# A change to a kernel

A Trainium2 kernel in raw Bass. Each change is traced through the code before it is run; then its result is given, and at the end why.

## The inputs

From the reference program:

~~~python
D_MODEL = 1024
BATCH = 1
SEQ = 512
DEPTH = 2
HEAD_DIM = 64
N_HEADS = D_MODEL // HEAD_DIM
N_MIXERS = 4
GROUP_HEADS = N_HEADS // N_MIXERS
GROUP_WIDTH = GROUP_HEADS * HEAD_DIM
D_FF = 4 * D_MODEL
NORM_EPS = 1e-6
Q_BLOCK = 128
NEG_INF = -1e30
FORCE = 1e30
TINY = 1e-30
N_BUCKETS = 32
MAX_DISTANCE = 128
N_BIAS_HEADS = 3 * GROUP_HEADS
MOBA_BLOCK = 256
MOBA_TOPK = 3
MOBA_Q_CHUNK = 64
NSA_KV_DIM = HEAD_DIM
CMP_LEN = 32
CMP_STRIDE = 16
CMP_HIDDEN = 256
SLC_LEN = 64
SLC_TOPN = 4
WINDOW = 512
DIFF_HALF = HEAD_DIM // 2
SPLIT_SIZES = ((GROUP_WIDTH,) * 3
               + (GROUP_WIDTH,) * 3
               + (GROUP_WIDTH,)
               + (NSA_KV_DIM,) * 6
               + (3 * GROUP_HEADS,)
               + (GROUP_WIDTH,) * 3)
D_IN = sum(SPLIT_SIZES)
D_FF_2 = 2816
D_POOL = 256
POOL_WINDOWS = (2, 4, 8, 16)
POOL_GROUP = D_POOL // len(POOL_WINDOWS)
D_CONV = 256
CONV_WIDTH = 3
NA_HEADS = 8
NA_HEAD_DIM = 64
D_NA = NA_HEADS * NA_HEAD_DIM
def setup_inputs(seed=0):
    out = dict(first_inputs(seed))
    for name, value in second_inputs(seed + 1).items():
        if name != "x":
            out[name + "_2"] = value
    return out
def setup_inputs(seed=0):
    import zlib
    import numpy as np
    out = dict(_drawn_inputs(seed))
    spreads = {}
    factors = {'cmp_pos_k': 23.094,
     'cmp_pos_v': 3.044,
     'diff_lambda': 15.2,
     'pool_scale_2': 3.249,
     'rpb_2': 64.0}
    for name, (base, spread) in spreads.items():
        noise = np.random.default_rng([zlib.crc32(name.encode()), seed]).standard_normal(out[name].shape)
        drawn = base * np.exp(spread * noise) if base else spread * noise
        out[name] = jnp.asarray(drawn.astype(out[name].dtype))
    for name, factor in factors.items():
        out[name] = (out[name] * factor).astype(out[name].dtype)
    return out
~~~

## The kernel

This version passes the check below. Parts that the changes do not touch are left out, as marked.

~~~python
import math
from collections import namedtuple
from contextlib import ExitStack
import numpy as np
import concourse.bass as bass
from concourse import mybir
ALU = mybir.AluOpType
ACT = mybir.ActivationFunctionType
AX = mybir.AxisListType
F32 = mybir.dt.float32
F32R = mybir.dt.float32r
P = 128
DEPTH = 2
SEQ = 512
D_MODEL = 1024
NT = SEQ // P
NC = D_MODEL // P
HEAD = 64
HEADS = 4
GROUP = HEADS * HEAD
PAIRS = HEADS // 2
# ... lines 22 to 26 left out
NEG = -1e30
N_BUCKETS, MAX_DISTANCE = 32, 128
CMP_LEN, CMP_STRIDE, CMP_HIDDEN = 32, 16, 256
N_CMP = (SEQ - CMP_LEN) // CMP_STRIDE + 1
CMP_PAD = 32
SLC_LEN, SLC_TOPN = 64, 4
N_SLC = SEQ // SLC_LEN
DIFF_HALF = HEAD // 2
# ... lines 35 to 38 left out
NA_HEADS, NA_PAIRS = 8, 4
NA_COLS = 16
RPB_W = 2 * NA_COLS - 1
RPB_H = 2 * GRID_H - 1
RPB_PAD = 32
# ... lines 44 to 49 stand in the diff
assert GRID_W == NT * NA_COLS and NA_COLS * GRID_H == P
PART = 8
PARTS1 = D_FF // P // PART
# ... lines 53 to 55 left out
BLOCKS_AT = 12 * SEQ
# ... lines 57 to 90 left out
NA_UNITS = NA_PAIRS * NT
# ... lines 92 to 96 left out
NA_AT = {name: n for n, name in enumerate(NA_ORDER)}
assert len(NA_ORDER) == NA_PIECES
STATS = 8
A_ORDER = ("c s w g p0 p1 C0 C1 v0 C2 C3 q0 C4 C5 k0 C6 C7 v1 "
           "q1 k1 v2 q2 k2 v3 q3 k3 v4 q4 k4 v5 q5 k5").split()
A_AT = {name: n for n, name in enumerate(A_ORDER)}
A_BANK = {name: n for n, name in enumerate(name for name in A_ORDER if name[0] != "C")}
# ... lines 104 to 110 stand in the diff
N_UNITS = len(UNITS)
N_STEPS = N_UNITS + 3
STAGES_A = 8
# ... lines 114 to 119 stand in the diff
    if u < STICKS.start:
        return u % RING
    if u in STICKS:
        return 1 + (u - STICKS.start) % (RING - 1)
    return (0, 3, 1, 2)[(u - STICKS.stop) % RING]
SLOT_OF = [ring_slot(u) for u in range(N_UNITS)]
HELD_BY = [max([v for v in range(u) if SLOT_OF[v] == SLOT_OF[u]], default=None) for u in range(N_UNITS)]
# ... lines 127 to 131 left out
OUT_A, OUT_B = 5, 3
# ... lines 133 to 142 left out
    at, out = 0, {}
# ... lines 144 to 147 left out
CONST, CONST_W = columns(ident=P, ones=P, neg_rows=12, head_ones=P, strict=SEQ, cover=N_SLC, past=NT * N_SLC,
# ... lines 149 to 152 left out
def emit(nc, x_in, weights, const_in, bucket_in, par1_in, par2_in, table_in, rpb_in, out):
    with ExitStack() as ctx:
        def sb(name, shape, dtype=F32):
            return ctx.enter_context(nc.sbuf_tensor(name, shape, dtype))
        def sem(name):
            return ctx.enter_context(nc.semaphore(name))
# ... lines 159 to 172 left out
        with ExitStack() as hidden_ctx:
            hidH = hidden_ctx.enter_context(nc.sbuf_tensor("hidH", [P, PART, SEQ], F32R))
            hidL = hidden_ctx.enter_context(nc.sbuf_tensor("hidL", [P, PART, SEQ], F32R))
        with ExitStack() as blocks_ctx:
            blocks_ctx.enter_context(nc.sbuf_tensor("below_blocks", [P, BLOCKS_AT], F32))
            blkH = blocks_ctx.enter_context(nc.sbuf_tensor("blkH", [P, CMP_LEN + 1, HEAD], F32R))
            blkL = blocks_ctx.enter_context(nc.sbuf_tensor("blkL", [P, CMP_LEN + 1, HEAD], F32R))
        with ExitStack() as scaled_ctx:
            scaled_ctx.enter_context(nc.sbuf_tensor("below_scaled", [P, 16 * SEQ], F32))
            scaledL = scaled_ctx.enter_context(nc.sbuf_tensor("scaledL", [P, NC, SEQ], F32R))
# ... lines 183 to 188 stand in the diff
            return par1[:, PAR1[name][0]:PAR1[name][1]]
        def p2(name):
            return par2[:, PAR2[name][0]:PAR2[name][1]]
# ... lines 192 to 194 left out
        def cut(n):
            place[0] += n
            assert place[0] <= 32 * SEQ
            return big[:, place[0] - n:place[0]]
        qT, kT, vT = cut(SEQ), cut(SEQ), cut(SEQ)
# ... lines 200 to 206 stand in the diff
        sel_bias = cut(2 * SEQ).rearrange("p (b s) -> p b s", b=2)
        blocks = sel_bias[:, :, :].rearrange("p b s -> p (b s)").rearrange("p (l n) -> p l n", l=CMP_LEN)
        one_row = sel_bias[:, 0, :]
        vs_nat = cut(SEQ).rearrange("p (t d) -> p t d", t=NT)
        vw_nat = cut(SEQ).rearrange("p (t d) -> p t d", t=NT)
        raw_size = NA_HEADS * GRID_H * NA_REACH
        assert raw_at + raw_size == place[0]
        rpb_raw = big[:, raw_at:raw_at + raw_size].rearrange("p (h r k) -> p h r k", h=NA_HEADS, r=GRID_H)
        pair_bias = cut(2 * NA_BIAS).rearrange("p (h k) -> p h k", h=2)
        cuts = (0, GRID_H * NA_REACH, GRID_H * (NA_REACH + NA_EDGE), NA_BIAS)
# ... lines 217 to 224 stand in the diff
            return a.rearrange("p (t d) -> p t d", t=NT)
        cores = [(qT, kT, v_nat), (side[:, 6, :], side[:, 7, :], v_nat_odd),
                 (mixT[:, 6, :], mixT[:, 7, :], by_tile(side[:, 0, :])),
                 (mixT[:, 2, :], mixT[:, 3, :], by_tile(side[:, 3, :])),
                 (side[:, 4, :], side[:, 5, :], vw_nat), (qT, kT, vs_nat)]
        stage_bias = [pair_bias[:, :, 0:SEQ], mixT[:, 0:2, :], None, None,
                      side[:, 1:3, :], pair_bias[:, :, 0:SEQ], side[:, 1:3, :], pair_bias[:, :, 0:SEQ]]
        t5_nsa = mixT[:, 0:4, :]
        logits = [score, pair_bias[:, :, 0:SEQ]]
        def logits_of(u):
            return logits[(u - FIRST[2]) % 2]
        def na_qkv(pair):
            if pair % 2 == 0:
                return qT, kT, v_nat
# ... lines 239 to 246 stand in the diff
        chunk_squares = space[:, 28:30, :]
        stat = rows[:, 1, :]
        square_sum, variance = space[:, 30, :], space[:, 31, :]
# ... lines 250 to 259 left out
        kc_diag = bit(2 * CMP_PAD)
# ... lines 261 to 263 left out
        cmax, csum = bit(NT * HEADS), bit(NT * HEADS)
        eps_norm, eps_ln, one_col = bit(1), bit(1), bit(1)
        lam_prod = bit(2 * DIFF_HALF)
        gx = bit(4 * CMP_PAD).rearrange("p (g n) -> p g n", g=4)
# ... lines 268 to 279 stand in the diff
            return ctx.enter_context(nc.psum_tensor(name, [P, SEQ], F32))
        acc = [bank("acc0"), bank("acc1")]
        scp = [bank("score0"), bank("score1")]
        trp = [bank("trans0"), bank("trans1")]
        outp, spare = bank("outp"), bank("spare")
# ... lines 285 to 302 left out
        x_turned, vec_ready, vec_copied, tab_set = (sem("x_turned"), sem("vec_ready"), sem("vec_copied"),
                                                            sem("tab_set"))
        scaled_hi, scaled_lo, out_done = sem("scaled_hi"), sem("scaled_lo"), sem("out_done")
        squared, summed, rstd_ready = sem("squared"), sem("summed"), sem("rstd_ready")
# ... lines 307 to 312 left out
        v_turned, v_copied = sem("v_turned"), sem("v_copied")
        bias_loaded = [None if a is None else sem(f"bias_loaded{n}") for n, a in enumerate(stage_bias)]
        bias_ready = sem("bias_ready")
        scores_ready, biased, exped, normed = sem("scores_ready"), sem("biased"), sem("exped"), sem("normed")
        sel_done, sel_ready = sem("sel_done"), sem("sel_ready")
        transposed, pt_ready, pv_done = sem("transposed"), sem("pt_ready"), sem("pv_done")
# ... lines 319 to 331 left out
        pair_read = sem("pair_read")
# ... lines 333 to 337 left out
        def settle(eng, *waits):
            waits = [(s, eng.compute_val(value)) for s, value in waits]
            eng.wait_ge(const_loaded, 16)
            for s, value in waits:
# ... lines 342 to 346 left out
        out_banks = [acc + trp, [spare, outp, scp[1], scp[0]]]
        def out_rows(half, t):
            return big[:, (2 * t + half) * SEQ:(2 * t + half + 1) * SEQ]
        def x_bank(t, half):
# ... lines 351 to 356 stand in the diff
        def _(sp):
            first = CONST["neg_rows"][1]
            sp.dma_start(const[:, 0:first], const_in[:, 0:first]).then_inc(const_loaded, 16)
            def piece(offset, width, slot, split):
                if split is not None:
                    sp.wait_ge(split_done, split)
                sp.dma_start(wraw[:, slot, 0:width], bass.AP(weights.tensor, offset, [[width, P], [1, width]])
# ... lines 364 to 370 left out
            sp.dma_start(const[:, first:], const_in[:, first:]).then_inc(const_rest, 16)
            def spread(head, heads):
                sp.dma_start(bias_scratch[head:head + heads],
                             bias_rows[head:head + heads].unsqueeze(1).to_broadcast([heads, P, SEQ + P])
                             ).then_inc(bias_stored[head // HEADS], 16)
# ... lines 376 to 400 left out
            for s in range(SLOTS - 1):
                last = DEPTH * (ROUNDS1 * SLOTS * size + layer_size)
                piece(last + s * size, PIECE, s, (ROUND_B2 + DEPTH * ROUNDS2 - 1) * SLOTS + s + 1)
            for half, t, copied in [(0, t, (out_copied[0], t + 1)) for t in range(NT)] + [
# ... lines 405 to 407 left out
                cols = slice(half * SEQ, (half + 1) * SEQ)
                sp.dma_start(out[t * P:(t + 1) * P, cols], out_rows(half, t)).then_inc(stored, 16)
            sp.wait_ge(stored, 2 * NT * 16)
        @block.tensor
        def _(pe):
# ... lines 413 to 448 left out
            def centred_group(d, rounds, gp, n, hi, lo, m):
# ... lines 450 to 464 left out
                pe.matmul(accum, share[:, :], centre[:, :], start=False, stop=True).then_inc(pieces_done, 1)
# ... lines 466 to 469 left out
            def norm(n, last, rnd):
# ... lines 471 to 473 left out
                pe.wait_ge(last_squared, last)
# ... lines 475 to 490 left out
            def half_of(a, hh):
                return a[HEAD * hh:HEAD * (hh + 1)]
            def q_tile(hh, t, q=qT):
                return half_of(q, hh)[:, t * P:(t + 1) * P]
            def v_head(hh, v=v_nat):
                return lambda j: v[:, j, HEAD * hh:HEAD * (hh + 1)]
# ... lines 497 to 500 left out
            def attention(layer):
# ... lines 502 to 522 left out
                def turn_values(core):
                    pe.wait_ge(v_ready, layer * 6 + (core + 1))
                    if core > 0:
                        pe.wait_ge(v_copied, layer * 6 + core)
# ... lines 527 to 605 left out
                def scores(u):
                    x = UNITS[u]
                    width = tiles_of(x)
# ... lines 609 to 614 left out
                    for b in range(2):
                        if u >= 1:
                            pe.wait_ge(biased, at + (2 * u + b - 1))
                        if x.kind == "nsa":
                            q, k, rows_of = side[:, 4 + x.pair, :], side[:, 1 + x.part, :], slice(HEAD * b, HEAD * (b + 1))
                        else:
                            q, k, _ = cores[x.stage - 2]
                            first = HEAD * x.part + DIFF_HALF * b if x.kind == "diff" else HEAD * b
# ... lines 623 to 625 left out
                def turn(u):
                    x = UNITS[u]
                    if u == 0:
                        pe.wait_ge(pc_copied, layer * 2 + 2)
                    else:
                        pe.wait_ge(pt_ready, at + 2 * u)
                    for b in range(1 if x.kind == "diff" else 2):
                        pe.wait_ge(normed, at + (2 * u + 2 if x.kind == "diff" else 2 * u + b + 1))
                        for j in range(x.t + 1):
                            mm = pe.transpose(trp[b][:, j * P:(j + 1) * P],
# ... lines 636 to 668 stand in the diff
                        block = first_block + n
                        index = R_ATT * SLOTS + first_piece + block // NC
                        if block % NC == 0 or n == 0:
# ... lines 672 to 674 left out
                        w = slice(block % NC * P, (block % NC + 1) * P)
# ... lines 676 to 686 left out
                for i in range(N_STEPS):
                    if i < N_UNITS:
                        scores(i)
                    thirds, halves = THIRD_STEP.count(i), HALF_STEP.count(i)
                    if thirds > 0:
# ... lines 692 to 698 stand in the diff
                    for _ in range(halves if thirds else halves - 1):
                        next(outs)
                    if 2 <= i < N_UNITS + 2:
# ... lines 702 to 705 left out
                    for pair in range(PAIRS):
                        if i == LAST[4 + pair] + 5:
                            pe.wait_ge(v_copied, layer * 6 + 6)
                            pe.wait_ge(df_sq, layer * PAIRS + pair + 1)
# ... lines 710 to 729 left out
            def na_turn_values(layer, pair):
                pe.wait_ge(v_ready, layer * NA_PAIRS + (DEPTH * 6 + pair + 1))
# ... lines 732 to 734 left out
            def neighbourhood(layer):
                mb = layer * (2 * NA_UNITS) + DEPTH * MAPS1
                nb = layer * (2 * NA_UNITS) + DEPTH * NORMS1
                tb = layer * (2 * NA_UNITS) + DEPTH * TRS1
                gp = layer * GPS2 + (GP_B2 + GP_NA)
                def scores(u):
                    pair, t = u // NT, u % NT
                    q, kk, _ = na_qkv(pair)
                    k0, n = NA_TILES[t]
# ... lines 744 to 746 left out
                    for hh in range(2):
                        if u >= 1:
                            pe.wait_ge(biased, mb + (2 * u + hh - 1))
                        pe.matmul(scp[hh][:, 0:n * P], q_tile(hh, t, q), half_of(kk, hh)[:, k0 * P:(k0 + n) * P],
                                  start=True, stop=True).then_inc(scores_ready, 1)
                def turn(u):
                    n = NA_TILES[u % NT][1]
                    for hh in range(2):
                        pe.wait_ge(normed, nb + (2 * u + hh + 1))
                        if u >= 1:
                            pe.wait_ge(pt_ready, tb + (2 * u + hh - 1))
                        for j in range(n):
# ... lines 759 to 779 stand in the diff
                first_groups(layer * SPLITS2 + SPLIT_B2, layer * ROUNDS2 + (ROUND_B2 + ROUND_NA), gp, acc + [outp])
                na_turn_values(layer, 0)
                fill = fills()
                for i in range(NA_STEPS):
# ... lines 784 to 791 stand in the diff
                    if i % NT == 2 and i // NT + 1 < NA_PAIRS:
                        na_turn_values(layer, i // NT + 1)
                    next(fill, None)
                for i in range(2):
                    settle(pe, (pooled, layer * 2 + i + 1))
                    for g in range(2):
                        mm = pe.matmul(half_of(scp[i], g)[:, :], half_of(p2("pool_w"), g)[:, i * HEAD:(i + 1) * HEAD],
                                       half_of(side[:, i, :], g), start=True, stop=True)
# ... lines 800 to 894 left out
        def _(act):
            def copy(to, src, scale=1.0):
                return act.activation(to, src, ACT.Copy, scale=scale)
# ... lines 898 to 901 left out
            def op_high(src, k, n=None):
                if n is not None:
                    act.wait_ge(op_raw, n * NC + k + 1)
                copy(opH[:, k, :], src[:, k, :]).then_inc(op_hi, 1)
# ... lines 906 to 911 left out
            def centred_squares(m, gp):
                act.wait_ge(centre_summed, m + 1)
                copy(centre[:, :], scp[0][:, :], -1.0 / P).then_inc(centre_ready, 1)
# ... lines 915 to 942 left out
            def load_stage_bias(stage):
                first = {0: HEADS, 4: 2 * HEADS, 6: 0}[stage // 2 * 2]
                load_t5(stage_bias[stage], first + stage % 2 * 2, 2, bias_loaded[stage])
            def attention(layer):
                at = layer * MAPS1
                done = layer * (ROUNDS1 * SLOTS)
                def high_for(n):
# ... lines 950 to 952 left out
                    copy(wH[:, slot, :], wraw[:, slot, :]).then_inc(high_done, 1)
                def out_of(name):
# ... lines 955 to 969 left out
                    copy(to, src[:, :], scale).then_inc(evacuated[m % 2], 1)
                    if name[0] == "v":
                        act.drain().then_inc(v_ready, 1)
                def values_by_key(core):
                    act.wait_ge(v_turned, layer * 6 + (core + 1))
                    copy(flat2(cores[core][2]), spare[:, :]).then_inc(v_copied, 1)
# ... lines 976 to 982 left out
                for i, to, src in ((1, vs_nat, trp[0]), (2, vw_nat, trp[1])):
                    act.wait_ge(ns_turned, layer * 3 + i)
                    copy(flat2(to), src[:, :])
                    copy(side[HEAD:P, i, :], side[0:HEAD, i, :]).then_inc(ns_keys, 1)
# ... lines 987 to 997 left out
                copy(rows[0:HEAD, 1, 0:CMP_HIDDEN], scp[0][0:HEAD, 0:CMP_HIDDEN]).then_inc(hid_out, 1)
# ... lines 999 to 1030 left out
                copy(pcT, trp[1][:, :]).then_inc(pc_copied, 1)
                act.wait_ge(imp_ready, layer + 1)
                act.wait_ge(pc_turned, layer * 2 + 2)
                copy(pcT, trp[0][:, :]).then_inc(pc_copied, 1)
# ... lines 1035 to 1037 left out
                def exponential(u):
                    x, pb = UNITS[u], 2 * SLOT_OF[u]
                    width = tiles_of(x)
                    if x.kind == "stick":
                        act.wait_ge(transposed, at + 2 * (HELD_BY[u] + 1))
                        act.wait_ge(biased, at + (2 * u + 2))
# ... lines 1044 to 1050 left out
                    for b in range(2):
                        m = (2 * u + b) % STATS
                        act.wait_ge(biased, at + (2 * u + b + 1))
                        a = ring[:, pb + b, 0:width]
# ... lines 1055 to 1057 left out
                def stick_weights(u):
                    x, pb = UNITS[u], 2 * SLOT_OF[u]
                    t = ring[:, pb:pb + 2, 0:tiles_of(x)]
                    act.wait_ge(sb_arg, layer * (PAIRS * NT) + (u - FIRST[2] + 1))
# ... lines 1062 to 1073 stand in the diff
                        act.wait_ge(pieces_done, done + R_ATT * SLOTS)
                    if k in (6, 7):
                        act.wait_ge(df_done, layer * PAIRS + (k - 5))
                    else:
                        act.wait_ge(stage_read, layer * STAGES_A + (CHUNK.index(k) + 1))
                    copy(opH[:, k, :], mixT[:, k, :]).then_inc(mix_hi, 1)
                for i in range(N_STEPS):
                    if i < N_UNITS:
# ... lines 1082 to 1093 left out
                    for stage, step in ((4, 17), (5, 25), (6, 33), (7, 41)):
                        if i == step:
                            act.wait_ge(bias_stored[2 if stage < 6 else 0], 16 * HEADS)
# ... lines 1097 to 1100 left out
                    for pair in range(PAIRS):
# ... lines 1102 to 1104 left out
                        if i == LAST[4 + pair] + 6:
                            act.wait_ge(df_sum, layer * PAIRS + pair + 1)
# ... lines 1107 to 1129 left out
            def neighbourhood(layer):
                mb = layer * (2 * NA_UNITS) + DEPTH * MAPS1
                tb = layer * (2 * NA_UNITS) + DEPTH * TRS1
                def out_of(n):
# ... lines 1134 to 1141 left out
                    elif name[0] == "k":
                        copy(kk.rearrange("p (c r) -> p r c", r=GRID_H), by_row).then_inc(done, 1)
                    elif name[0] == "v":
                        copy(vT.rearrange("p (c r) -> p r c", r=GRID_H), by_row).then_inc(done, 1)
                        act.drain().then_inc(v_ready, 1)
                    else:
                        copy(side[:, int(name[1]), :], src).then_inc(done, 1)
                def values_by_key(pair):
                    act.wait_ge(v_turned, layer * NA_PAIRS + (DEPTH * 6 + pair + 1))
                    copy(flat2(na_qkv(pair)[2]), spare[:, :]).then_inc(v_copied, 1)
                def exponential(u):
                    width = NA_KEYS[u % NT]
                    for hh in range(2):
                        m = 2 * u + hh
                        if u >= 2:
                            act.wait_ge(transposed, tb + (m - 3))
                        act.wait_ge(biased, mb + (m + 1))
                        act.activation(prob[:, m % 4, 0:width], score[:, hh, 0:width], ACT.Exp,
# ... lines 1160 to 1171 stand in the diff
                    if i + 2 < NA_PIECES:
                        out_of(i + 2)
                    if i < NA_UNITS:
# ... lines 1175 to 1207 left out
            act.dma_start(bucket, bucket_in).then_inc(table_loaded, 16)
            act.dma_start(tab33[0:N_BUCKETS, :], table_in).then_inc(table_loaded, 16)
# ... lines 1210 to 1212 left out
            copy(tab33[N_BUCKETS:N_BUCKETS + 1, :], c("neg_rows")[N_BUCKETS:N_BUCKETS + 1, :]).then_inc(tab_set, 1)
            for t in range(NT):
                act.wait_ge(x_turned, 2 * t + 1)
                act.activation(x_part(squares, t, 0), by_chunk(x_bank(t, 0)), ACT.Square).then_inc(squared, 1)
                copy(x_part(xT, t, 0), by_chunk(x_bank(t, 0))).then_inc(evacuated[0], 1)
                settle(act, (evacuated[1], t + 1))
                act.activation(x_part(squares, t, 1), x_part(xT, t, 1), ACT.Square).then_inc(squared, 1)
                if t == 1:
# ... lines 1221 to 1225 left out
                    act.dma_start(bias_rows[:, :], vec).then_inc(rows_stored, 16)
# ... lines 1227 to 1267 left out
            for t in (2, 3):
                act.wait_ge(out_turned, NT + t + 1)
                copy(out_rows(1, t), out_banks[1][t][:, :]).then_inc(out_copied[2], 1)
        @block.vector
        def _(dve):
# ... lines 1273 to 1325 left out
            def layer_norm(m, which, at):
                gains = [p2("ln_g")[:, which * NC + k:which * NC + k + 1] for k in range(NC)]
                biases = [p2("ln_b")[:, which * NC + k:which * NC + k + 1] for k in range(NC)]
                def centre(k):
# ... lines 1330 to 1362 left out
            def attention(layer):
# ... lines 1364 to 1389 left out
                def compressed_bias():
                    settle(dve, (t5_loaded, layer * 16 + 16))
                    for t in range(NT):
                        n = (t + 1) * P // CMP_STRIDE - 1
                        first = (NT - 1 - t) * P + CMP_LEN - 1
# ... lines 1395 to 1441 left out
                dve.tensor_tensor(flat(pcg), flat(pcg), spread(cmax), ALU.subtract).then_inc(cmp_shift, 1)
# ... lines 1443 to 1452 left out
                dve.tensor_tensor(flat(pc), flat(pc), spread(csum), ALU.mult).then_inc(pc_ready, 1)
# ... lines 1454 to 1481 left out
                def add_bias(u):
                    x = UNITS[u]
                    width = tiles_of(x)
                    for b in range(2):
                        m = (2 * u + b) % STATS
                        waits = [(scores_ready, at + (2 * u + b + 1))]
                        if x.kind == "stick":
                            if u == STICKS.start:
                                waits.append((transposed, at + 2 * (LOGITS_HELD + 1)))
                            elif u >= STICKS.start + 2:
                                waits.append((sb_arg, layer * len(STICKS) + (u - STICKS.start - 1)))
                            settle(dve, *waits)
                            dve.tensor_tensor(logits_of(u)[:, b, 0:width], scp[b][:, 0:width],
                                              c("strict")[:, SEQ - width:SEQ], ALU.add).then_inc(biased, 1)
                            continue
                        if x.kind == "nsa" and x.part == 0:
                            waits.append((sel_ready, layer * (2 * PAIRS * NT) + (2 * (x.pair * NT + x.t) + b + 1)))
# ... lines 1499 to 1505 stand in the diff
                        if HELD_BY[u] is not None:
                            waits.append((transposed, at + 2 * (HELD_BY[u] + 1)))
                        settle(dve, *waits)
                        dve.tensor_tensor_reduce(ring[:, 2 * SLOT_OF[u] + b, 0:width], scp[b][:, 0:width], bias, -1.0, 3e38,
                                                 ALU.add, ALU.min, negmax[:, m:m + 1]).then_inc(biased, 1)
                def weigh(u):
                    x, pb = UNITS[u], 2 * SLOT_OF[u]
                    width = tiles_of(x)
# ... lines 1514 to 1533 left out
                    if x.kind == "nsa":
                        first = (1 + x.part) * HEADS + x.pair * 2
# ... lines 1536 to 1549 left out
                def heads_of(stage):
                    dve.wait_ge(pv_done, at + 2 * (LAST[stage] + 1))
# ... lines 1552 to 1590 left out
                for i in range(N_STEPS):
# ... lines 1592 to 1607 left out
                    for pair in range(PAIRS):
                        if i == LAST[4 + pair] + 7:
                            dve.wait_ge(df_rstd, layer * PAIRS + pair + 1)
# ... lines 1611 to 1627 left out
                for d in range(NC):
# ... lines 1629 to 1631 left out
                    last = (d + 1) * OUT_B // NC > d * OUT_B // NC
# ... lines 1633 to 1637 left out
            def neighbourhood(layer):
                mb = layer * (2 * NA_UNITS) + DEPTH * MAPS1
                tb = layer * (2 * NA_UNITS) + DEPTH * TRS1
# ... lines 1641 to 1646 left out
                def add_bias(u):
                    pair, t = u // NT, u % NT
                    n = NA_TILES[t][1] * NA_COLS
                    part = (0, 1, 1, 2)[t]
                    bias = (first_bias, inner_bias, last_bias)[part]
                    for hh in range(2):
                        m = 2 * u + hh
                        waits = [(scores_ready, mb + (m + 1))]
                        if hh == 0:
                            waits.append((bias_ready, layer * (3 * NA_PAIRS) + (3 * pair + part + 1)))
                        if u >= 1:
                            waits.append((exped, mb + (m - 1)))
                        settle(dve, *waits)
                        to, src = (a.rearrange("p (k r) -> p k r", r=GRID_H)
                                   for a in (score[:, hh, 0:NA_KEYS[t]], scp[hh][:, 0:NA_KEYS[t]]))
                        dve.tensor_tensor_reduce(to, src, bias[:, hh, :, 0:n].rearrange("p r k -> p k r"), -1.0, 3e38,
                                                 ALU.add, ALU.min, negmax[:, m % STATS:m % STATS + 1]
                                                 ).then_inc(biased, 1)
# ... lines 1665 to 1676 left out
                def heads_of(pair):
                    dve.wait_ge(pv_done, tb + (2 * NT * (pair + 1)))
                    dve.tensor_scalar(mixT[:, pair + 4, :].rearrange("p (r t c) -> p t r c", r=GRID_H, t=NT),
                                      outp[:, :].rearrange("p (t r c) -> p t r c", r=GRID_H, t=NT), 1.0, None, ALU.mult
                                      ).then_inc(pair_read, 1)
# ... lines 1682 to 1765 left out
            dve.memset(eps_norm, NORM_EPS)
            dve.memset(eps_ln, LN_EPS)
            dve.memset(one_col, 1.0)
# ... lines 1769 to 1777 stand in the diff
                    dve.wait_ge(w_loaded[t], 16)
                    split_piece(t)
# ... lines 1780 to 1784 left out
            with dve.Fori(0, DEPTH) as layer:
# ... lines 1786 to 1791 left out
                with dve.Fori(0, PARTS1) as part:
                    rounds = layer * ROUNDS1 + part * R_PART1 + ROUND_MLP
                    tiles = layer * (PARTS1 * PART) + part * PART
                    for j in range(PART):
                        waits = [(pieces_done, rounds * SLOTS + (j + 1)), (rstd_ready, layer * 2 + 2)]
                        if j >= 2:
                            waits.append((relu_ready, tiles + (j - 1)))
                        settle(dve, *waits)
# ... lines 1800 to 1828 left out
        def _(pool):
# ... lines 1830 to 1849 left out
            def window_means(i):
# ... lines 1851 to 1860 left out
                for w in POOL_WINDOWS[0:2 * i + 2]:
                    lo, hi = (1, 0) if w == 2 else (w // 4, w // 4)
# ... lines 1863 to 1868 left out
                    if w in POOL_WINDOWS[2 * i:2 * i + 2]:
                        g = slice(HEAD * done, HEAD * (done + 1))
                        pool.tensor_tensor(pcT[g], pads[at][g, border:border + SEQ],
                                           c("inv_count")[g, i * SEQ:(i + 1) * SEQ], ALU.mult)
                        pool.drain()
                        pool.tensor_tensor(side[g, i, :], pcT[g], side[g, i, :], ALU.subtract)
                        done += 1
                pool.drain().then_inc(pooled, 1)
            finish(pool, pool_end)
# ... lines 1878 to 1883 stand in the diff
                settle(pool, (sel_done, layer + 1))
                for u, x in enumerate(UNITS):
# ... lines 1886 to 1897 stand in the diff
                            stage_bias[x.stage][:, hh, SEQ - width:SEQ].rearrange("p (j k) -> p j k", k=SLC_LEN),
                            sel_neg[:, x.t, 0:width // SLC_LEN].unsqueeze(2).to_broadcast([P, width // SLC_LEN, SLC_LEN]),
                            ALU.add).then_inc(sel_ready, 1)
                for u in STICKS:
                    t = ring[:, 2 * SLOT_OF[u]:2 * SLOT_OF[u] + 2, 0:tiles_of(UNITS[u])]
                    settle(pool, (sb_sums, layer * len(STICKS) + (u - STICKS.start + 1)))
                    pool.tensor_tensor(t, t, logits_of(u)[:, :, 0:tiles_of(UNITS[u])], ALU.add).then_inc(sb_arg, 1)
# ... lines 1905 to 1915 left out
            for layer in range(DEPTH):
# ... lines 1917 to 1923 left out
                for pair in range(NA_PAIRS):
                    for to, cols, mask, last in ((first_bias, slice(NA_COLS, NA_REACH), "mask_first", 0),
                                                 (inner_bias, slice(0, NA_REACH), "mask_inner", 2),
                                                 (last_bias, slice(0, NA_EDGE), "mask_last", 3)):
                        if pair > 0:
                            pool.wait_ge(biased, mb + 2 * ((pair - 1) * NT + last + 1))
# ... lines 1930 to 1947 left out
def _constants():
    a = np.zeros((P, CONST_W), np.float32)
    def put(name, v):
        lo, hi = CONST[name]
# ... lines 1952 to 1972 left out
    for name, tile in (("first", 0), ("inner", 1), ("last", NT - 1)):
        left = np.clip(tile * NA_COLS + qc - NA_COLS // 2, 0, GRID_W - NA_COLS)
        first, n = NA_TILES[tile]
# ... lines 1976 to 1982 left out
def _pieces(inputs):
# ... lines 1984 to 1989 left out
    at = np.concatenate([[0], np.cumsum(sizes)]).tolist()
    for l in range(DEPTH):
        w = g["w_in"][l]
        def cols(i, pair):
# ... lines 1994 to 1999 left out
        for name in A_ORDER:
# ... lines 2001 to 2009 left out
            else:
                first = (0, 14, 3)[n // 2]
# ... lines 2012 to 2017 left out
        for part in range(PARTS1):
# ... lines 2019 to 2022 left out
    for l in range(DEPTH):
# ... lines 2024 to 2034 left out
        heads = NC * P
        for name in NA_ORDER:
            n = int(name[1])
            lo = n * P if name[0] == "s" else heads + "qkv".index(name[0]) * NA_HEADS * HEAD + n * P
# ... lines 2039 to 2044 left out
def _parameters(g):
    a = np.zeros((DEPTH + 1, P, PAR1_W), np.float32)
    b = np.zeros((DEPTH, P, PAR2_W + NA_HEADS * GRID_H * NA_REACH), np.float32)
    def put(to, cols, l, name, v):
        lo, hi = cols[name]
# ... lines 2050 to 2069 left out
        at = (RPB_PAD - 1 + (np.arange(NA_HEADS) * RPB_H * RPB_W)[None, :, None, None]
              + ((GRID_H - 1 - row)[:, None, None, None] + np.arange(GRID_H)[None, None, :, None]) * RPB_W
              - col[:, None, None, None] + np.arange(NA_REACH)[None, None, None, :])
# ... lines 2073 to 2076 left out
def kernel(**inputs):
# ... lines 2078 to 2081 left out
    const, bucket = _constants()
# ... lines 2083 to 2101 left out
~~~

## The check

Each version is built for the chip and then run in the instruction-level simulator with its race detector on. The run must end, and the outputs must be finite and agree with the reference within bounds. A version can fail by a data race, a semaphore race, a deadlock, NaN or inf, wrong values, a read of memory that it has not written, or a refusal by the build. The simulator fills memory that was never written with NaN and refuses most reads of bytes that still belong to an earlier tile.

## Change 1, to the kernel above

~~~diff
--- before.py
+++ after.py
@@ -44,6 +44,7 @@
 RPB_SIZE = NA_HEADS * GRID_H * RPB_W + 2 * RPB_PAD
 NA_TILES = ((0, 2), (0, 3), (1, 3), (2, 2))
 NA_KEYS = [n * P for _, n in NA_TILES]
+NA_RUNS = ((1, 0, 3), (2, 3, 4), (2, 1, 3), (0, 0, 2), (3, 2, 4))
 NA_REACH = 3 * NA_COLS
 NA_EDGE = 2 * NA_COLS
 NA_BIAS = GRID_H * (NA_REACH + 2 * NA_EDGE)
@@ -104,7 +105,7 @@
 assert len(A_ORDER) == R_ATT * SLOTS
 STREAM = A_ORDER[A_AT["k2"]:]
 Unit = namedtuple("Unit", "kind stage pair t part")
-UNITS = [Unit("nsa", pair, pair, t, branch) for pair in range(PAIRS) for t in range(NT) for branch in range(2)]
+UNITS = [Unit("nsa", pair, pair, t, branch) for pair in range(PAIRS) for branch in range(2) for t in range(NT)]
 UNITS += [Unit("stick", 2 + pair, pair, t, 0) for pair in range(PAIRS) for t in range(NT)]
 UNITS += [Unit("diff", 4 + pair, pair, t, hh) for pair in range(PAIRS) for hh in range(2) for t in range(NT)]
 UNITS += [Unit("moba", 6 + pair, pair, t, 0) for pair in range(PAIRS) for t in range(NT)]
@@ -114,6 +115,11 @@
 FIRST = [min(u for u, x in enumerate(UNITS) if x.stage == stage) for stage in range(STAGES_A)]
 LAST = [max(u for u, x in enumerate(UNITS) if x.stage == stage) for stage in range(STAGES_A)]
 CHUNK = [4, 5, 0, 1, 6, 7, 2, 3]
+def group_of(u):
+    return UNITS[u].stage, UNITS[u].part if UNITS[u].kind == "nsa" else 0
+GROUP_START = [max(v for v in range(u + 1) if v == 0 or group_of(v - 1) != group_of(v)) for u in range(N_UNITS)]
+ENDS_GROUP = [u == N_UNITS - 1 or group_of(u) != group_of(u + 1) for u in range(N_UNITS)]
+TURNED = 13 * P
 STICKS = range(FIRST[2], LAST[3] + 1)
 RING = 4
 def ring_slot(u):
@@ -183,6 +189,13 @@
         big = sb("big", [P, 32 * SEQ])
         rows = sb("rows", [P, 2, SEQ])
         small = sb("small", [P, 1024])
+        with ExitStack() as cmp_ctx:
+            cmp_bias, cmp_mask, pc, pcg = (cmp_ctx.enter_context(nc.sbuf_tensor(n, [P, NT, HEADS, CMP_PAD], F32))
+                                           for n in ("cmp_bias", "cmp_mask", "pc", "pcg"))
+        turned0 = sb("turned0", [P, 4 * NT * HEADS * CMP_PAD])
+        with ExitStack() as centre_ctx:
+            centre = centre_ctx.enter_context(nc.sbuf_tensor("centre", [P, SEQ], F32R))
+        v_nat_odd = sb("v_nat_odd", [P, NT, P])
         def c(name):
             return const[:, CONST[name][0]:CONST[name][1]]
         def p1(name):
@@ -200,7 +213,7 @@
         v_nat = cut(SEQ).rearrange("p (t d) -> p t d", t=NT)
         side = cut(8 * SEQ).rearrange("p (i s) -> p i s", i=8)
         assert place[0] == BLOCKS_AT
-        probT = cut(2 * SEQ).rearrange("p (b s) -> p b s", b=2)
+        turned1 = cut(TURNED)
         ring = cut(2 * RING * SEQ).rearrange("p (b s) -> p b s", b=2 * RING)
         score, prob = ring[:, 0:2, :], ring[:, 2:2 * RING, :]
         raw_at = place[0] - 2 * SEQ
@@ -217,8 +230,13 @@
         inner_bias, first_bias, last_bias = (
             pair_bias[:, :, a:b].rearrange("p h (r k) -> p h r k", r=GRID_H) for a, b in zip(cuts, cuts[1:]))
         pcT = cut(SEQ)
-        v_nat_odd = cut(SEQ).rearrange("p (t d) -> p t d", t=NT)
         assert place[0] <= 32 * SEQ
+        turned = [a[:, 0:TURNED].rearrange("p (b s) -> p b s", s=P) for a in (turned0, turned1)]
+        def turned_tile(hh, t, first, n):
+            at = 3 * first + t
+            return turned[hh][:, at:at + 3 * (n - 1) + 1:3, :]
+        def turned_row(hh, key, first, last):
+            return turned[hh][:, 3 * key + first:3 * key + last, :].rearrange("p b s -> p (b s)")
         def flat2(a):
             return a[:, :, :].rearrange("p t d -> p (t d)")
         def by_tile(a):
@@ -239,8 +257,8 @@
             return rows[:, 0, :], rows[:, 1, :], v_nat_odd
         def tiles_of(unit):
             return (unit.t + 1) * P
-        bucket = score[:, :, :].rearrange("p b s -> p (b s)")[0:N_BUCKETS + 1, 0:SEQ + P]
-        vec = probT[:, :, :].rearrange("p b s -> p (b s)")[0:12, 0:SEQ + P]
+        bucket = side[:, 4:6, :].rearrange("p b s -> p (b s)")[0:N_BUCKETS + 1, 0:SEQ + P]
+        vec = turned1[0:12, 0:SEQ + P]
         squares = space[:, 16:16 + NC, :]
         evac = space[:, 24:26, :]
         raw = space[:, 26:28, :]
@@ -268,12 +286,7 @@
         gt = bit(4 * CMP_PAD).rearrange("p (g n) -> p g n", g=4)
         h1v = sb("h1v", [P, 2, HEADS, CMP_PAD])
         vc_diag = sb("vc_diag", [P, GROUP])
-        cmp_bias = sb("cmp_bias", [P, NT, HEADS, CMP_PAD])
-        cmp_mask = sb("cmp_mask", [P, NT, HEADS, CMP_PAD])
-        pc = sb("pc", [P, NT, HEADS, CMP_PAD])
-        pcg = sb("pcg", [P, NT, HEADS, CMP_PAD])
         beats = score[:, 0, :].rearrange("p (b n) -> p b n", b=2)
-        centre = sb("centre", [P, SEQ], F32R)
         share = sb("share", [P, P], F32R)
         tab33 = sb("tab33", [N_BUCKETS + 1, 12])
         def bank(name):
@@ -351,6 +364,8 @@
             return (acc, trp)[t % 2][half]
         def x_part(a, t, half):
             return a[:, half * SLOTS:(half + 1) * SLOTS, t * P:(t + 1) * P]
+        def by_key(bank, n):
+            return bank[:, 0:n * P].rearrange("p (j s) -> p j s", s=P)
         def by_chunk(bank):
             return bank[:, :].rearrange("p (k s) -> p k s", k=SLOTS)
         @block.sync
@@ -636,33 +651,30 @@
                                               ring[:, 2 * SLOT_OF[u] + b, j * P:(j + 1) * P], ident)
                         mm.then_inc(transposed, 2 if x.kind == "diff" else 1)
                 def values(u):
-                    x = UNITS[u]
-                    if u == FIRST[x.stage]:
+                    x, start = UNITS[u], GROUP_START[u]
+                    if start == FIRST[x.stage]:
                         if x.kind != "nsa":
                             pe.wait_ge(v_copied, layer * 6 + (x.stage - 1))
                         if x.stage > 0:
                             pe.wait_ge(stage_read, layer * STAGES_A + x.stage)
                     pe.wait_ge(pt_ready, at + (2 * u + 2))
-                    heads = [x.part] if x.kind == "diff" else [0, 1]
-                    cols = slice(x.t * P, (x.t + 1) * P)
+                    opens, closes = x.kind != "nsa" or x.part == 0, x.kind != "nsa" or x.part == 1
                     if x.kind == "nsa" and x.part == 0:
-                        for hh in heads:
+                        for hh in range(2):
                             lo = x.pair * P + HEAD * hh
-                            pe.matmul(half_of(outp, hh)[:, cols], vc_diag[:, lo:lo + HEAD], pcT[:, cols],
+                            pe.matmul(half_of(outp, hh)[:, :], vc_diag[:, lo:lo + HEAD], pcT[:, :],
                                       start=True, stop=False)
-                    for j in range(x.t + 1):
-                        for hh in heads:
+                        opens = False
+                    for j in range(NT):
+                        for hh in range(2):
                             if x.kind == "nsa":
                                 v = (vs_nat, vw_nat)[x.part][:, j, HEAD:2 * HEAD]
                             else:
                                 v = cores[x.stage - 2][2][:, j, HEAD * hh:HEAD * (hh + 1)]
-                            opens = j == 0 and x.kind != "nsa"
-                            closes = j == x.t and not (x.kind == "nsa" and x.part == 0)
-                            mm = pe.matmul(half_of(outp, hh)[:, cols], v,
-                                           probT[:, 0 if x.kind == "diff" else hh, j * P:(j + 1) * P],
-                                           start=opens, stop=closes)
-                            if j == x.t:
-                                mm.then_inc(pv_done, 2 if x.kind == "diff" else 1)
+                            mm = pe.matmul(half_of(outp, hh)[:, j * P:SEQ], v, turned_row(hh, j, j, NT),
+                                           start=opens and j == 0, stop=closes and j == NT - 1)
+                            if j == NT - 1:
+                                mm.then_inc(pv_done, u + 1 - start)
                 def out_group(d, order, first_block, first_piece, m):
                     pe.wait_ge(evacuated[m % 2], gp + m // 2)
                     for n, k in enumerate(order):
@@ -692,7 +704,7 @@
                         next(fill)
                     elif halves > 0:
                         next(outs)
-                    if i >= 3:
+                    if i >= 3 and ENDS_GROUP[i - 3]:
                         values(i - 3)
                     for _ in range(thirds - 1):
                         next(fill)
@@ -759,21 +771,18 @@
                             mm = pe.transpose(trp[hh][:, j * P:(j + 1) * P],
                                               prob[:, 2 * (u % 2) + hh, j * P:(j + 1) * P], ident)
                         mm.then_inc(transposed, 1)
-                def values(u):
-                    pair, t = u // NT, u % NT
-                    k0, n = NA_TILES[t]
+                def values(pair):
                     v = na_qkv(pair)[2]
-                    if t == 0:
-                        pe.wait_ge(v_copied, layer * NA_PAIRS + (DEPTH * 6 + pair + 1))
-                        if pair > 0:
-                            pe.wait_ge(pair_read, layer * NA_PAIRS + pair)
-                    pe.wait_ge(pt_ready, tb + (2 * u + 2))
-                    for j in range(n):
+                    pe.wait_ge(v_copied, layer * NA_PAIRS + (DEPTH * 6 + pair + 1))
+                    if pair > 0:
+                        pe.wait_ge(pair_read, layer * NA_PAIRS + pair)
+                    pe.wait_ge(pt_ready, tb + 2 * NT * (pair + 1))
+                    for n, (key, first, last) in enumerate(NA_RUNS):
                         for hh in range(2):
-                            mm = pe.matmul(outp[HEAD * hh:HEAD * (hh + 1), t * P:(t + 1) * P], v_head(hh, v)(k0 + j),
-                                           probT[:, hh, j * P:(j + 1) * P], start=j == 0, stop=j == n - 1)
-                            if j == n - 1:
-                                mm.then_inc(pv_done, 1)
+                            mm = pe.matmul(outp[HEAD * hh:HEAD * (hh + 1), first * P:last * P], v_head(hh, v)(key),
+                                           turned_row(hh, key, first, last), start=n == 0, stop=n == len(NA_RUNS) - 1)
+                            if n == len(NA_RUNS) - 1:
+                                mm.then_inc(pv_done, NT)
                 def fills():
                     for n in range(3, NA_PIECES):
                         yield from na_piece(layer, n)
@@ -784,8 +793,8 @@
                     if i < NA_UNITS:
                         scores(i)
                     next(fill, None)
-                    if i >= 2:
-                        values(i - 2)
+                    if i >= 2 and (i - 2) % NT == NT - 1:
+                        values((i - 2) // NT)
                     if 1 <= i <= NA_UNITS:
                         turn(i - 1)
                     next(fill, None)
@@ -1062,12 +1071,12 @@
                     act.activation(t, t, ACT.Exp).then_inc(normed, 2)
                 def turned_out(u):
                     x = UNITS[u]
-                    width = tiles_of(x)
-                    if u >= 1:
+                    if 0 < u == GROUP_START[u]:
                         act.wait_ge(pv_done, at + 2 * u)
                     for b in range(1 if x.kind == "diff" else 2):
                         act.wait_ge(transposed, at + (2 * u + 2 if x.kind == "diff" else 2 * u + b + 1))
-                        copy(probT[:, b, 0:width], trp[b][:, 0:width]).then_inc(pt_ready, 2 if x.kind == "diff" else 1)
+                        copy(turned_tile(x.part if x.kind == "diff" else b, x.t, 0, x.t + 1), by_key(trp[b], x.t + 1)
+                             ).then_inc(pt_ready, 2 if x.kind == "diff" else 1)
                 def mix_high(n):
                     k = MIX_ORDER[n]
                     if n == 0:
@@ -1160,12 +1169,12 @@
                                        bias=negmax[:, m % STATS:m % STATS + 1], scale=-1.0,
                                        accum_out=denom[:, m % STATS:m % STATS + 1]).then_inc(exped, 1)
                 def turned_out(u):
-                    width = NA_KEYS[u % NT]
+                    first, n = NA_TILES[u % NT]
+                    if u > 0 and u % NT == 0:
+                        act.wait_ge(pv_done, tb + (2 * u))
                     for hh in range(2):
-                        if u >= 1:
-                            act.wait_ge(pv_done, tb + (2 * u))
                         act.wait_ge(transposed, tb + (2 * u + hh + 1))
-                        copy(probT[:, hh, 0:width], trp[hh][:, 0:width]).then_inc(pt_ready, 1)
+                        copy(turned_tile(hh, u % NT, first, n), by_key(trp[hh], n)).then_inc(pt_ready, 1)
                 out_of(0)
                 out_of(1)
                 for i in range(NA_STEPS):
@@ -1499,7 +1508,7 @@
                             bias = sel_bias[:, b, 0:width]
                         else:
                             bias = t5_cols(stage_bias[x.stage], x.part if x.kind == "diff" else b, x.t)
-                            if u == FIRST[x.stage] or x.kind == "nsa" and u == FIRST[x.stage] + 1:
+                            if u == FIRST[x.stage] or x.kind == "nsa" and x.t == 0:
                                 waits.append((bias_loaded[x.stage], layer * 16 + 16))
                         if u == STICKS.stop:
                             waits.append((sb_arg, layer * len(STICKS) + len(STICKS) - 1))
@@ -1769,9 +1778,6 @@
             dve.memset(vc_diag[:, :], 0.0)
             dve.memset(kc_diag, 0.0)
             dve.memset(h1v[:, :, :, :], 0.0)
-            dve.memset(pc[:, :, :, :], 0.0)
-            dve.memset(pcg[:, :, :, :], 0.0)
-            dve.memset(cmp_bias[:, :, :, :], NEG)
             dve.memset(pair_bias, 0.0)
             for t in range(NT):
                 if t < SLOTS - 1:
@@ -1878,6 +1884,10 @@
             with pool.Fori(0, DEPTH) as layer:
                 stage = layer * STAGES1 + 1
                 begin(pool, stage + ST_ATT)
+                pool.memset(cmp_bias[:, :, :, :], NEG)
+                pool.memset(pc[:, :, :, :], 0.0)
+                pool.memset(pcg[:, :, :, :], 0.0)
+                pool.drain()
                 settle(pool, (rstd_ready, layer * 2 + 1))
                 pool.memset(blkL[:, :, :].bitcast(F32), 0.0).then_inc(low_cleared, 1)
                 at = layer * MAPS1
@@ -1886,12 +1896,13 @@
                     if x.kind != "nsa" or x.part == 1:
                         continue
                     width = tiles_of(x)
+                    before = max([v for v in range(u) if UNITS[v].part == 0], default=None)
                     for hh in range(2):
                         waits = []
                         if u == FIRST[x.stage] and hh == 0:
                             waits.append((bias_loaded[x.stage], layer * 16 + 16))
-                        if u >= 2:
-                            waits.append((biased, at + (2 * (u - 2) + hh + 1)))
+                        if before is not None:
+                            waits.append((biased, at + (2 * before + hh + 1)))
                         settle(pool, *waits)
                         pool.tensor_tensor(
                             sel_bias[:, hh, 0:width].rearrange("p (j k) -> p j k", k=SLC_LEN),
~~~

### Trace

1. The diff, hunk by hunk.
- `NA_RUNS`: key runs for the neighbourhood values.
- `UNITS`: NSA order becomes pair, branch, t.
- `GROUP_START`, `ENDS_GROUP`, `TURNED = 1664`.
- `cmp_bias`, `cmp_mask`, `pc`, `pcg` are opened and closed, then `turned0` takes their place; likewise `centre`, then `v_nat_odd`.
- `probT` becomes `turned1`; `v_nat_odd` leaves `big`; `turned_tile` and `turned_row` are new.
- `bucket` moves to `side[:, 4:6]`, `vec` to `turned1`.
- Old `cmp_*` and `centre` allocations go; `by_key` is new.
- PE `values` runs once per group, with larger `pv_done` increments.
- The same for the neighbourhood `values(pair)`.
- ACT `turned_out` (both): new destinations, fewer `pv_done` waits.
- DVE: the `bias_loaded` condition changes; three startup memsets go.
- Pool: three memsets and a drain per layer; a new `before` wait.

2. Index map. `at = 3 * first + t`, so key k and tile t use block 3k+t. Causal: key 0 gives 0..3, key 1 gives 4..6, key 2 gives 8, 9, key 3 gives 12. No two coincide and the highest is 12 of 13. The slice for t=3, n=4 is 3:13:3; for t=0, 0:1:3. Neighbourhood: t0 gives 0, 3; t1 gives 1, 4, 7; t2 gives 5, 8, 11; t3 gives 9, 12. Distinct too. `turned_row` reads 3k+first to 3k+last, contiguous; for key 2, first 1, last 3, blocks 7 and 8, both written.

3. Does every query tile get every key through `NA_RUNS`? Key 1 serves t0..t2, key 2 serves t3 then t1..t2, key 0 serves t0..t1, key 3 serves t2..t3. t0 has {1,0}, t1 {1,2,0}, t2 {1,2,3}, t3 {2,3}: this equals `NA_TILES`.

4. Written bits. Only n=0 has `start`; it covers columns 0:384. The Trainium skill's PSUM page says the first flag clears bits over the whole 2 KiB bank on the quadrants written, and that a later matmul overwrites where the bit is clear. Thus (2,3,4) overwrites 384:512, and everything after adds. The heads write partitions 0..63 and 64..127, in different quadrants, so neither start clears the other's bits. In attention, j=0 opens all 512 columns, and j=1..3 add on 128:512, 256:512, 384:512. For NSA part 0 the compressed matmul opens 512 columns and sets `opens = False`; part 1 has `opens` false and adds on it. No mixed region remains.

5. `pv_done`. NSA group 0..3: each head adds u+1-start = 4, total 8 = 2·4. Sticks likewise. Diff stages hold eight units in one group since `group_of` gives 0 for part: each head adds 8, total 16. After a group ending at u the total is 2(u+1), which is what `heads_of` awaits with `LAST[stage] + 1`, and what `turned_out` awaits with `2 * u` at the next start. Neighbourhood: NT per head, 8 per pair, matching `2 * NT * (pair + 1)`. All increments come from PE in order, and the waits are at totals.

6. Can the fewer waits cycle? PE step i runs `values(i-3)` before `turn(i-2)`. At i=6, values(3) needs `pt_ready` 8, which comes from turned_out(3), fed by turn(3) at step 5. turned_out(4) awaits `pv_done` 8 and transposed from turn(4), later in step 6. No cycle. At the end i=N_UNITS+2 runs values(N_UNITS-1). Neighbourhood: i=5 runs values(0), whose turn(3) was at step 4. Reverse hazard: is a turned block overwritten before use? Only at a group start, which waits. At u=0 of a layer, the prior values lie behind `begin`, whose body is left out, and behind the new layer's PE transposes.

7. Diff routing: part selects `turned[0]` or `turned[1]`, both filled over eight units, and values run afterwards for both heads. Transposes still use `trp[0]` only.

8. Are values read late, after v changed? Neighbourhood `values(p-1)` is issued at step 4p+1; `na_turn_values` for pair p+1, same buffer, is at 4p+2. The skill says matmuls complete in program order, and ACT copies after `v_turned`, so it holds. `vs_nat` was last needed at unit 14, now 11; `vw_nat` still at 15.

9. Selection order. Pool goes pair, t; `before` for u=1 is 0, for u=8 is 3. `biased` at 2·3+hh+1 is that unit's bias read of the same `sel_bias` half. DVE's `sel_ready` index 2(pair·NT+t)+b+1 equals the Pool count. Part 1 first meets the bias at u=4 and u=12, where `x.t == 0` waits.

10. Space in `big`, in units of 512 floats: 12 + 3.25 + 8 + 2 + 2 + 3.5 + 1 = 31.75 of 32. `raw_at` = 21.25, plus 6 = 27.25 = end of `vw_nat`, so the assert holds. Outside `big`, 8 KiB and 2 KiB replace 8 KiB and 2 KiB.

11. Shifted regions. `score` now spans 15.25..17.25 and would meet `squares` (16..24), which startup writes; `bucket` no longer sits there but at 8..10. `vec` stays at 12. `rpb_raw` reaches into `raw`, `pair_bias` and `pcT` into `square_sum` and `variance`. These belong to norm and projection stages; the orderings are partly left out. No printed line shows them live together.

12. `turned0` over `cmp_*`. turned_out(0) needs turn(0), which waits `pc_copied` for both `pcT` copies and `normed`, which follows the compressed work. So reads of `pc` and `pcg` precede. In layer 1 the cells hold weights, so who restores NEG and zeros? Pool's memsets after `begin`, then `drain`, then the `blkL` memset with `low_cleared`. DVE's wait on `low_cleared` is left out, as is the call to `compressed_bias()`; the increment placed after the memsets can carry the order. `cmp_mask` was absent from the removed startup memsets, which suggests it is built inside attention; its writer is left out.

13. `centre` over `v_nat_odd`: ACT writes both. PE's reads of `centre` precede its later `v_turned`, which ACT awaits before writing `v_nat_odd`. The reverse holds because `centre` comes after the neighbourhood on PE through `centre_summed`.

14. Operands: `turned_tile` keeps dim 0 as partitions with a free step of 384, legal for ACT; `by_key` matches its shape. Moving widths stay at or below 512. Pool's memsets touch SBUF only.

15. Weighing: arithmetic, counters, indices and bits all agree. The riskiest new access is Pool's per-layer memset of `cmp_bias` against DVE's writes, closed in the printed lines by its place ahead of `.then_inc(low_cleared, 1)`, with the matching wait unseen. A pass is the forecast; a race there or among the shifted `big` regions is the residual doubt.

Verdict before the run: it passes the check (chance of passing: 70 in 100).

### Result

The version passed the check. It also gave the right result on a Trainium2 chip.

## Why change 1 passed

A near version failed with a data race:

~~~text
RaceCondition: Single-core race (core 0)
WRITE(big) without proper synchronization with prior op READ(big) which is PE instruction #9, but this WRITE is only synchronized with PE instructions through #4.
Prior Instruction I-858 :  PE Matmult wait:S[tab_set]>=1 out=[dt.float32@spare_set:[[512, 12], [1, 512]]] in=[dt.float32@big_set+7808:[[16384, 33], [1, 512]], dt.float32@tab33_set:[[12, 33], [1, 12]]] start_tensor_calc=True stop_tensor_calc=True tile_size=(64, 32) tile_position=(0, 0) 
[cut]
~~~

From that version to this one:

~~~diff
--- before.py
+++ after.py
@@ -258,5 +258,5 @@
         def tiles_of(unit):
             return (unit.t + 1) * P
-        bucket = score[:, :, :].rearrange("p b s -> p (b s)")[0:N_BUCKETS + 1, 0:SEQ + P]
+        bucket = side[:, 4:6, :].rearrange("p b s -> p (b s)")[0:N_BUCKETS + 1, 0:SEQ + P]
         vec = turned1[0:12, 0:SEQ + P]
         squares = space[:, 16:16 + NC, :]
~~~

One place where the change can break is at startup, in `big`. With `turned1 = cut(TURNED)` taking 1664 columns where `probT` took 1024, `score` moves from column 7168 to 7808. A `bucket` on `score`, 640 columns wide, would then end at 8448 instead of 7808. `squares = space[:, 16:16 + NC, :]` starts at 8192, if `space` views `big` in blocks of 512 (its definition is left out).

The kernel before the change was kept safe by disjoint addresses alone. Here `bucket = side[:, 4:6, :]` places it at 4096 to 4735, clear of `squares`.

The near version differs only in that line. Its message names a PE matmul reading `big_set+7808`, 33 partitions by 512, with `tab33_set` as the other operand: the bucket lookup. That read reaches 8319. The writer is cut from the message; likely it is ACT's first `act.activation(x_part(squares, t, 0), ...)`, whose t = 0 piece includes columns 8192 to 8319. In the printed lines ACT waits there only for `x_turned`, which fits "only synchronized with PE instructions through #4" against a reader that is #9.

The rule comes from the message: a write over bytes that another engine reads needs an order covering that read.

The trace in hindsight. The forecast was right. Step 11 decided it: `score` at 15.25 to 17.25 blocks meets `squares` at 16 to 24, and `bucket` "no longer sits there but at 8..10". Recounted, 7808 to 8831 against 8192, and 4096 to 4735.



Step 15 put the greatest risk on the `cmp_bias` memset, whereas the near run shows the `bucket` placement breaking. Steps 6, 11, 12 and 13 leaned on left-out lines: `begin`, the orderings over `big`, the `low_cleared` wait and the order of `centre` after the neighbourhood. The pass settles those doubts for the simulator, and the right result on the chip agrees. No second fault was named.

To carry over. When a resized buffer shifts its neighbours inside one shared allocation, recompute the start and end of every alias of the shifted views, startup scratch included, and check each new overlap for a wait that covers the other engine's read.
